# A change to a kernel

A Trainium2 kernel in raw Bass. Each change is traced through the code before it is run; then its result is given, and at the end why.

## The inputs

From the reference program:

~~~python
D_MODEL = 1024
BATCH = 1
SEQ = 256
DEPTH = 1
D_MIX = D_MODEL
LRU_WIDTH = D_MIX // 4
LRU_BLOCKS = 4
LRU_CONV = 4
LRU_C = 8.0
HG_HEADS = 4
HG_DK = 64
HG_DV = 64
HG_CHUNK = 64
ATT_HEADS = 8
ATT_HD = 64
MOBA_BLOCK = 256
MOBA_TOPK = 3
Q_BLOCK = 64
D_FF = 4 * D_MODEL
EPS = 1e-6
NEG = -1e30
TINY = 1e-30
SPLITS = (LRU_WIDTH, LRU_WIDTH,
          HG_HEADS * HG_DK, HG_HEADS * HG_DK, HG_HEADS * HG_DV, HG_HEADS * HG_DV,
          ATT_HEADS * ATT_HD, ATT_HEADS * ATT_HD, ATT_HEADS * ATT_HD)
D_IN = sum(SPLITS)
D_OUT_CAT = LRU_WIDTH + HG_HEADS * HG_DV + ATT_HEADS * ATT_HD
GLA_HEADS = 4
GLA_DK = 128
GLA_DV = 256
GLA_RANK = 16
GLA_TAU = 16.0
GLA_CHUNK = 64
GLA_QK = GLA_HEADS * GLA_DK
GLA_V = GLA_HEADS * GLA_DV
SGU_GROUPS = 8
SGU_CH = D_MODEL // SGU_GROUPS
SGU_W = SGU_GROUPS * SGU_CH
SGU_CHUNK = 128
PEER_HEADS = 8
PEER_NKEYS = 128
PEER_NEXP = PEER_NKEYS * PEER_NKEYS
PEER_DQ = 256
PEER_TOPK = 16
PEER_BLOCK = 128
IN_WIDTH = sum(IN_SIZES)
def setup_inputs(seed=0):
    out = dict(first_inputs(seed))
    for name, value in second_inputs(seed + 1).items():
        if name != "x":
            out[name + "_2"] = value
    return out
def setup_inputs(seed=0):
    import zlib
    import numpy as np
    out = dict(_drawn_inputs(seed))
    spreads = {}
    factors = {'lru_ba': 8.0,
     'lru_bx': 8.0,
     'hg_norm_w': 4.724,
     'lru_out_norm': 2.936,
     'b_ada_2': 4.011,
     'norm1_w_2': 8.0,
     'b_alpha_2': 8.0,
     'gla_norm_w_2': 8.0,
     'sgu_ln_w_2': 8.0,
     'sgu_ln_b_2': 8.0,
     'sgu_b_2': 8.0,
     'norm2_w_2': 8.0,
     'peer_w_q_2': 8.0,
     'peer_keys1_2': 8.0,
     'peer_keys2_2': 8.0,
     'peer_down_2': 8.0,
     'peer_up_2': 8.0,
     'final_norm_w_2': 2.818}
    for name, (base, spread) in spreads.items():
        noise = np.random.default_rng([zlib.crc32(name.encode()), seed]).standard_normal(out[name].shape)
        drawn = base * np.exp(spread * noise) if base else spread * noise
        out[name] = __import__('jax').numpy.asarray(drawn.astype(out[name].dtype))
    for name, factor in factors.items():
        out[name] = (out[name] * factor).astype(out[name].dtype)
    return out
~~~

## The kernel

This version passes the check below. Parts that the changes do not touch are left out, as marked.

~~~python
import concourse.bass as bass
from concourse import mybir
from concourse.alu_op_type import AluOpType as ALU
from contextlib import ExitStack
import numpy as np
F32 = mybir.dt.float32
F32R = mybir.dt.float32r
U32 = mybir.dt.uint32
BF16 = mybir.dt.bfloat16
ACT = mybir.ActivationFunctionType
AX = mybir.AxisListType
P = 128
D = 1024
T = 256
TT = T // P
KC = D // P
# ... lines 17 to 19 left out
R = 4
# ... lines 21 to 23 left out
T_IN_QK = T_IN_M + N_IN_M
T_WOUT = T_IN_QK + N_IN_F
T_FFN = T_WOUT + N_WOUT
T_IN2_F = T_FFN + 2 * N_FFN
T_IN2_M = T_IN2_F + N_IN2_F
T_WOUT2 = T_IN2_M + N_IN2_M
T_WQ = T_WOUT2 + N_WOUT2
T_PEER = T_WQ + N_WQ
T_UP = T_PEER + N_PEER
T_END = T_UP + N_PEER
HALF = N_PEER // 2
N_ADA = 48
ADA_FIRST = 40
ADA_IN_FFN = 9
GROUPS = ["mix_T", "in_M", "y_T", "wout", "mlp_T", "ffn", "in2_T", "m_sv", "m_su", "m_v", "m_r",
# ... lines 39 to 42 left out
def acc_freed(group, bank):
    before = GROUPS[:GROUPS.index(group)]
# ... lines 45 to 50 left out
    last = before[-1]
# ... lines 52 to 63 left out
    return ("turned_lo", turn(last[:-2], 4, bank + 1)) if last in TRANSPOSES else (READ_OUT[last], bank + 1)
def acc_filled(group, bank):
    before = GROUPS[:GROUPS.index(group)]
    n = sum(4 if g in TRANSPOSES else 3 for g in before) + bank + 1
# ... lines 68 to 72 left out
for _name, _n in [("mix", 8), ("mlp", 8), ("n1", 8), ("n2", 8), ("ygain", 8), ("bada", 32), ("c", 8),
# ... lines 74 to 77 left out
LEVELS = [1, 2, 4, 8, 16, 32, 64]
TOT_AT = {2: 0, 4: 256, 8: 384, 16: 448, 32: 480, 64: 496}
F_ORDER = [0, 1, 2, 3, 6, 7, 4, 5, 8, 12, 9, 13, 10, 14, 11, 15]
# ... lines 81 to 83 left out
IN2_BANKS = [0, 1, 4, 5]
def turn_bank(group, b):
    return 4 + b if group == "merged_T" else T_BANKS[b]
# ... lines 87 to 100 stand in the diff
    return ROOTS.index(name) + 1
class Steps:
    def __init__(self, eng, sem):
# ... lines 104 to 110 left out
def build(nc, x, stream, ada, cols, rows, lru_w, hgmask, causal, alibi, iota, walr, wup, sguw, keys, out):
    ctx = ExitStack()
    with ctx:
# ... lines 114 to 116 left out
        def S(name):
            if name not in sems:
                sems[name] = ctx.enter_context(nc.semaphore(name))
            return sems[name]
# ... lines 121 to 123 left out
        xhl = sb("xhl", [P, 2, KC, T], F32R)
# ... lines 125 to 134 left out
        xres = xs[:, :].rearrange("p (a d) -> p a d", a=TT)
# ... lines 136 to 152 left out
        xn = take(2048, TT, D)
# ... lines 154 to 184 left out
        mv, mr, mga, mgb, msu, msv = (take(2048, TT, D) for _ in range(6))
# ... lines 186 to 198 left out
        sgw = take(1024, 8, P)
# ... lines 200 to 208 left out
        ky = take(256, 2, P)
# ... lines 210 to 233 left out
        bank = [ctx.enter_context(nc.psum_tensor(f"bank{i}", [P, 512], F32)) for i in range(8)]
# ... lines 235 to 248 left out
        hi_done, lo_done, tile_used = S("hi_done"), S("lo_done"), S("tile_used")
        acc_ready = S("acc_ready")
# ... lines 251 to 253 left out
        def _(sp):
            def tile(slot, row, free):
                if free is not None:
                    sp.wait_ge(lo_done, free)
                sp.dma_start(raw[:, slot, :], stream[bass.ds(row, P), :]).then_inc(raw_full[slot], 16)
            tile(0, 0, None)
            x_halves = x.rearrange("p (a d) -> p a d", a=TT)
            sp.dma_start(xres[:, :, 0:512], x_halves[:, :, 0:512]).then_inc(S("x_in0"), 16)
            sp.dma_start(ident[:, :], iota[:, P:2 * P]).then_inc(S("ident_in"), 16)
            sp.dma_start(col[:, :], cols).then_inc(S("col_in"), 16)
            sp.dma_start(xres[:, :, 512:1024], x_halves[:, :, 512:1024]).then_inc(S("x_in1"), 16)
# ... lines 265 to 271 left out
            def ada_tile(n, row=None, free=None):
                if free is None and n >= R:
                    free = n - R + 1
                if free is not None:
                    sp.wait_ge(ada_used, free)
                src = ada[n * P:(n + 1) * P, :] if row is None else ada[bass.ds(row, P), :]
                sp.dma_start((adar if n < ADA_FIRST else adar2)[:, n % R, :], src).then_inc(ada_full[n % R], 16)
# ... lines 279 to 291 left out
            with sp.Fori(0, 6) as i:
                for u in range(R):
# ... lines 294 to 296 left out
                    ada_tile(n, i * (R * P) + n * P, i * R + (n - R + 1))
            ada_tile(ADA_FIRST - 1)
# ... lines 299 to 306 left out
            sp.dma_start(sgw.rearrange("p a b -> p (a b)"), sguw).then_inc(S("consts2_in"), 16)
            sp.dma_start(gla_w, rows[:, D:2 * D].to_broadcast([P, D])).then_inc(S("consts2_in"), 16)
            sp.dma_start(caus, causal).then_inc(S("consts2_in"), 16)
            with sp.Fori(0, (T_WOUT2 + 4 - T_IN2_F - 8) // R) as i:
# ... lines 311 to 313 left out
            for n in range(ADA_FIRST, ADA_FIRST + R):
                ada_tile(n)
            for n in range(T_WOUT2 + 4, T_WOUT2 + 8):
                tile(n % R, n * P, n - R + 1)
            for n in range(ADA_FIRST + R, ADA_FIRST + R + 4):
                ada_tile(n)
            for n in range(T_WQ, T_WQ + 8):
                tile(n % R, n * P, n - R + 1)
# ... lines 322 to 339 stand in the diff
            sp.dma_start(fin_g, g_spill).then_inc(S("last_in"), 16)
            sp.dma_start(fin_w, rows[:, 4 * D:5 * D].to_broadcast([P, D])).then_inc(S("last_in"), 16)
            with sp.Fori(0, (T_END - T_UP - HALF - 8) // R) as i:
                for u in range(R):
                    tile(u, i * (R * P) + (T_UP + HALF + 8 + u) * P, i * R + (T_UP + HALF + 8 - R + u + 1))
# ... lines 345 to 352 left out
        def _(pool):
# ... lines 354 to 357 left out
            def los(a, b):
                with pool.Fori(0, (b - a) // R) as i:
# ... lines 360 to 364 left out
            def rs(name, tt=None):
                a = 2 * (RS_AT + SS[name])
                return st[:, a:a + 2] if tt is None else st[:, a + tt:a + tt + 1]
            def root(sem, count, total, dst, scale):
# ... lines 369 to 371 left out
                nc.gpsimd.tensor_tensor(dst, dst, neghalf[:, 0:dst.shape[-1]], ALU.pow).then_inc(S("roots"), 1)
# ... lines 373 to 378 left out
            root(S("squares"), squared("mix"), s_(SS["mix"]), rs("mix"), 1.0 / D)
            for n in range(2, R):
                lo(n, n + 1)
            los(R, T_WOUT)
            root(S("hg_ss"), 1, hss, hrs, 1.0 / 64)
            lo(T_WOUT % R, T_WOUT + 1)
            root(S("squares"), squared("lru"), s_(SS["lru"]), rs("lru"), 1.0 / 256)
            los(T_WOUT + 1, T_WOUT + R + 2)
            root(S("squares"), squared("att"), s_(SS["att"]), rs("att"), 1.0 / 512)
            los(T_WOUT + R + 2, T_IN2_F + R - 1)
            for tt in range(TT):
                pool.wait_ge(S("both_sq"), tt + 1)
                nc.gpsimd.tensor_tensor(rs("n1", tt), rs("n1", tt), neghalf[:, 0:1], ALU.pow).then_inc(S("roots"), 1)
            root(S("squares"), squared("fin"), s_(SS["fin"]), rs("fin"), 1.0 / D)
            pool.wait_ge(S("in2_left"), 2)
            los(T_IN2_F + R - 1, T_IN2_M + 8 + R - 1)
            root(S("squares"), squared("sgv"), s_(SS["sgv"]), rs("sgv"), 1.0 / D)
            los(T_IN2_M + 8 + R - 1, T_IN2_M + 40 + R - 1)
            root(S("gla_ss"), 8, gss, grs, 1.0 / 256)
            los(T_IN2_M + 40 + R - 1, T_WQ + 1)
            root(S("squares"), squared("wq", 1), s_(SS["n2"])[:, 0:1], rs("n2", 0), 1.0 / D)
            part = s_(SS["n2"])[:, 1:2]
            pool.wait_ge(S("wq_sq"), 1)
            own(nc.gpsimd.tensor_scalar(part, in2_sq[:, 2:3], 1.0 / D, EPS, ALU.mult, ALU.add))
            pool.wait_ge(S("wq_sq"), 2)
            own.sync()
# ... lines 405 to 411 stand in the diff
                part, dst = s_(SS["last"])[:, tt:tt + 1], rs("out", tt)
                pool.wait_ge(S("last_sq"), 2 * tt + 1)
                own(nc.gpsimd.tensor_scalar(part, in2_sq[:, 2 * tt:2 * tt + 1], 1.0 / D, EPS, ALU.mult, ALU.add))
# ... lines 415 to 418 left out
                nc.gpsimd.tensor_tensor(dst, dst, neghalf[:, 0:1], ALU.pow).then_inc(S("roots"), 1)
        @block.scalar
        def _(act):
            def hi(slot, group, used):
                act.wait_ge(raw_full[slot], group * 16 + 16)
                if used is not None:
                    act.wait_ge(tile_used, used)
                nc.scalar.activation(whi[:, slot, :], raw[:, slot, :], ACT.Copy).then_inc(hi_done, 1)
            def his(a, b):
                with act.Fori(0, (b - a) // R) as i:
                    for u in range(R):
                        hi((a + u) % R, i + (a + u) // R, i * R + (a + u + 1 - R))
                upper_of(b - (b - a) % R, b)
            def upper_of(a, b):
                for n in range(a, b):
                    hi(n % R, n // R, n + 1 - R)
            own = Steps(act, S("act_steps"))
            def rs(name, tt):
                a = 2 * (RS_AT + SS[name]) + tt
                return st[:, a:a + 1]
# ... lines 439 to 443 left out
            def upper_among(group, gains, banks):
                for b in banks:
                    act.wait_ge(acc_ready, acc_filled(group, b))
                    for j in range(2):
                        k = 2 * b + j
                        last = nc.scalar.activation(xh[:, k, :], bank[T_BANKS[b]][:, j * T:(j + 1) * T], ACT.Copy,
                                                    scale=gains[:, k:k + 1])
# ... lines 451 to 485 left out
            nc.scalar.activation(tiny[:, 0:2], tiny[:, 0:2], ACT.Exp, scale=-1.0).then_inc(S("lam_exp"), 1)
# ... lines 487 to 491 left out
            act.wait_ge(S("in_f"), 4)
# ... lines 493 to 507 left out
            act.wait_ge(S("in_f"), 6)
            nc.scalar.activation(bank[7][:, :].rearrange("p (a b) -> p a b", a=2), zF[:, 6:8, :], ACT.Sigmoid)\
                .then_inc(S("f_sig"), 1)
            nc.scalar.activation(hk, zF[:, 6:8, :], ACT.Sigmoid, scale=-1.0).then_inc(S("k_sig"), 1)
            upper_of(R + 6, R + 8)
            act.wait_ge(S("in_f"), 8)
# ... lines 514 to 529 left out
            nc.scalar.activation(sg, zM[:, :, 256:512], ACT.Tanh, scale=0.5).then_inc(S("sg_tanh"), 1)
# ... lines 531 to 543 left out
            def head_pT(h):
                act.wait_ge(S("a_tr"), h + 1)
                if h >= 2:
                    act.wait_ge(S("a_o"), h - 1)
                nc.scalar.activation(pT[:, h % 2, :], bank[3 if h < 6 else h - 2][:, 0:384], ACT.Copy).then_inc(S("a_pT"), 1)
            def y_upper(b):
                act.wait_ge(acc_ready, acc_filled("y_T", b))
                for j in range(2):
                    k = 2 * b + j
                    last = nc.scalar.activation(xh[:, k, :], bank[Y_BANKS[b]][:, j * T:(j + 1) * T], ACT.Copy,
                                                scale=c_("ygain", k))
                last.then_inc(S("turned_hi"), 1)
            upper_of(T_IN_QK + 5, T_IN_QK + 6)
            head_exp(0)
            upper_of(T_IN_QK + 6, T_IN_QK + 7)
            head_exp(1)
            head_pT(0)
            upper_of(T_IN_QK + 7, T_WOUT)
            head_pT(1)
            head_exp(2)
            upper_of(T_WOUT, T_WOUT + 1)
            head_pT(2)
            act.wait_ge(S("lru_tr"), 1)
            for tt in range(TT):
                sums(bank[0][:, tt * T:(tt + 1) * T], tt, 256, hb, s_(SS["lru"]), S("squares"))
            head_exp(3)
            upper_of(T_WOUT + 1, T_WOUT + 2)
            head_pT(3)
            head_exp(4)
# ... lines 573 to 586 stand in the diff
                act.wait_ge(S("att_y"), tt + 1)
                act.wait_ge(S("squares"), squared("lru"))
                sums(y[:, tt, 512:1024], tt, 512, xn, s_(SS["att"]), S("squares"))
            for b in (2, 3):
                y_upper(b)
            upper_of(T_WOUT + R + 2, T_FFN + 2)
            upper_among("mlp_T", c_("mlp"), (0, 1))
            act.wait_ge(S("x1_done"), 3)
            sums(xres[:, 0, :], 0, D, xn, s_(SS["mlp"]), S("squares"))
            upper_of(T_FFN + 2, T_FFN + 3)
            upper_among("mlp_T", c_("mlp"), (2, 3))
            act.wait_ge(S("x1_done"), 4)
            sums(xres[:, 1, :], 1, D, xn, s_(SS["mlp"]), S("squares"))
            upper_of(T_FFN + 3, T_FFN + R)
            def unit(slot, used, n):
                act.wait_ge(tile_used, used)
# ... lines 603 to 630 left out
            for tt in range(TT):
                act.wait_ge(S("in2_sq"), 2 * tt + 2)
                act.wait_ge(S("roots"), rooted(f"in2{tt}"))
# ... lines 634 to 638 left out
            def read_out(group, tiles_end, dst, func, sum_to=None):
                for b in range(4):
                    if b < 3:
                        act.wait_ge(acc_ready, acc_filled(group, b))
                    else:
                        act.wait_ge(tile_used, tiles_end)
# ... lines 645 to 653 left out
            for tt in range(TT):
                nc.scalar.activation(xn[:, tt, :], msv[:, tt, :], ACT.Square, bias=s_(SS["sgm"])[:, tt:tt + 1],
                                     accum_out=s_(SS["sgv"])[:, tt:tt + 1]).then_inc(S("squares"), 1)
# ... lines 657 to 665 left out
            nc.scalar.activation(t3, t1, ACT.Exp, scale=-1.0 / 16).then_inc(S("g_dec"), 1)
            act.wait_ge(S("g_diffx"), 1)
            nc.scalar.activation(t1[:, :, 0:P], t1[:, :, 0:P], ACT.Exp, scale=-1.0 / 16)
            nc.scalar.activation(t1[:, :, P:T], tG[:, :, P:T], ACT.Exp, scale=1.0 / 16).then_inc(S("g_dec"), 1)
            his(T_IN2_M + 24 + 3, T_IN2_M + 32 + 3)
            act.wait_ge(S("r_out"), 4)
            nc.scalar.activation(xn, mr, ACT.Sigmoid).then_inc(S("r_sig"), 1)
            his(T_IN2_M + 32 + 3, T_IN2_M + 40 + 3)
            read_out("m_ga", T_IN2_M + 40, mga, ACT.Sigmoid)
            act.wait_ge(S("r_gated"), 1)
            act.wait_ge(S("gla_o"), 1)
            for tt in range(TT):
                for h in range(4):
                    nc.scalar.activation(xn[:, tt, h * T:(h + 1) * T],
                                         bank[4 + 2 * tt + h // 2][:, (h % 2) * T:(h % 2 + 1) * T], ACT.Square,
                                         accum_out=gss[:, 4 * tt + h:4 * tt + h + 1]).then_inc(S("gla_ss"), 1)
            upper_of(T_IN2_M + 40 + 3, T_WOUT2 + 2)
# ... lines 683 to 685 left out
            upper_of(T_WOUT2 + 2, T_WOUT2 + 3)
            act.wait_ge(tile_used, T_IN2_M + 48)
            nc.scalar.activation(bank[3][:, :], bank[3][:, :], ACT.Sigmoid).then_inc(S("gb_out"), 1)
            upper("merged_T", first=4)
            upper_of(T_WOUT2 + 3, T_WQ)
            upper_of(T_WQ, T_WQ + 1)
            act.wait_ge(S("x3_done"), 2)
            sums(xres[:, 0, :], 0, D, xn, s_(SS["n2"]), S("squares"))
            upper_of(T_WQ + 1, T_WQ + 2)
            for b in (2, 3):
                act.wait_ge(S("x3_done"), b + 1)
# ... lines 697 to 711 stand in the diff
            his(T_WQ + R, T_PEER + R)
            act.wait_ge(S("spilled"), 32)
            def expert_units(c, i):
                k = i * R if i is not None else 0
                if c < HALF:
                    act.wait_ge(tile_used, k + (T_PEER + c + 1))
# ... lines 718 to 725 left out
            with act.Fori(0, EXP_AT // R) as i:
# ... lines 727 to 730 left out
            with act.Fori(0, (HALF - EXP_AT) // R) as i:
# ... lines 732 to 734 left out
            with act.Fori(0, HALF // R) as i:
                for u in range(R):
                    expert_units(HALF + u, i)
            def expert_upper(c, i, ahead=True):
                k = i * R if i is not None else 0
                if not (c < R and i is None):
                    act.wait_ge(tile_used, k + (T_UP + c + 1 - R))
# ... lines 742 to 745 left out
                nc.scalar.activation(bank[5][:, 0:T], src, ACT.Copy).then_inc(S("u_hi"), 1)
# ... lines 747 to 762 left out
            for b in range(4):
                act.wait_ge(S("x4_done"), b + 1)
                at = (b // 2, slice((b % 2) * 512, (b % 2 + 1) * 512))
                nc.scalar.activation(last_sq[:, at[0], at[1]], xres[:, at[0], at[1]], ACT.Square,
                                     accum_out=in2_sq[:, b:b + 1]).then_inc(S("last_sq"), 1)
                if b == 1:
                    act.wait_ge(S("fin_weighted"), 2)
                    act.wait_ge(S("roots"), rooted("last0"))
# ... lines 771 to 773 left out
            act.wait_ge(S("roots"), rooted("last1"))
# ... lines 775 to 777 left out
        def _(pe):
            def f_tile(slot, count, dst, turned=None, ks=range(KC)):
                pe.wait_ge(lo_done, count)
                for k in ks:
                    if turned and k % 2 == 0:
                        pe.wait_ge(S("turned_lo"), turn(turned, 4, k // 2 + 1))
# ... lines 784 to 787 left out
                if KC - 1 in ks:
                    last.then_inc(tile_used, 1)
# ... lines 790 to 795 left out
            def f_tile_wide(slot, count, dst, turned=None):
                pe.wait_ge(lo_done, count)
                for k in range(KC):
                    if turned and k % 2 == 0:
                        pe.wait_ge(S("turned_lo"), turn(turned, 4, k // 2 + 1))
# ... lines 801 to 804 left out
                    else:
                        nc.tensor.matmul(dst[:, 0:T], l_, xh[:, k, :], start=False, stop=False)
                        nc.tensor.matmul(dst, h_, xhl[:, :, k, :], start=False, stop=True).then_inc(tile_used, 1)
            def m_tile(slot, count, ah, al, group=None, start=False, final=False, banks=range(4),
# ... lines 809 to 811 left out
                for b in banks:
# ... lines 813 to 821 left out
                    if used and b == banks[-1]:
                        last.then_inc(tile_used, 1)
                    elif final:
                        last.then_inc(acc_ready, 1)
            def m_group(a, group, turned=None, before=lambda k: None, within={}):
                for k in range(KC):
                    before(k)
                    if turned and k % 2 == 0:
                        pe.wait_ge(S("turned_lo"), turn(turned, 4, k // 2 + 1))
                    def part(**kw):
                        m_tile((a + k) % R, a + k + 1, xh[:, k, :], xl[:, k, :], group if k == 0 else None,
                               final=(k == KC - 1), **kw)
                    if k in within:
                        part(banks=(0, 1), used=False)
                        within[k]()
                        part(banks=(2, 3))
                    else:
                        part()
            def m_group_by_banks(a, group, late, turned=None, before=lambda k: None, within={}, ahead=lambda b, k: None,
                                 order=range(4)):
                def tile(k, **kw):
                    m_tile((a + k) % R, a + k + 1, xh[:, k, :], xl[:, k, :], final=(k == KC - 1), **kw)
                for k in range(KC - late):
                    before(k)
                    if turned and k % 2 == 0:
                        pe.wait_ge(S("turned_lo"), turn(turned, 4, k // 2 + 1))
# ... lines 848 to 854 left out
                for b in order:
                    for k in range(KC - late, KC):
                        if turned and b == 0 and k % 2 == 0:
                            pe.wait_ge(S("turned_lo"), turn(turned, 4, k // 2 + 1))
                        ahead(b, k)
                        tile(k, banks=(b,), used=b == 3)
            def turn_of(group, src, ready, tt, bs):
                for b in bs:
                    read = 2 * tt + b // 2
                    pe.wait_ge(S(ready), (X1_ORDER.index(read) if group == "mlp_T" else read) + 1)
# ... lines 865 to 869 left out
                        last = nc.tensor.transpose(bank[turn_bank(group, b)][:, j * T + tt * P:j * T + (tt + 1) * P],
                                                   src[:, tt, k * P:(k + 1) * P], ident[:, :])
                    if tt:
# ... lines 873 to 887 stand in the diff
                        for j in range(2):
                            k = 2 * b + j
                            last = nc.tensor.transpose(bank[first + b][:, j * T + tt * P:j * T + (tt + 1) * P],
# ... lines 891 to 902 left out
            for b in range(4):
                if b == 2:
                    warm_up(4)
                pe.wait_ge(S(f"x_in{b // 2}"), 16)
                for tt in range(TT):
                    for j in range(2):
                        k = 2 * b + j
                        last = nc.tensor.transpose(bank[b][:, j * T + tt * P:j * T + (tt + 1) * P],
                                                   xres[:, tt, k * P:(k + 1) * P], ident[:, :])
                last.then_inc(acc_ready, 1)
            def lru_gates():
                pe.wait_ge(S("consts1_in"), 64)
                pe.wait_ge(S("xc_done"), 1)
                for g in range(2):
                    for c in range(2):
                        for b in range(2):
                            ps = slice(64 * b, 64 * b + 64)
                            last = nc.tensor.matmul(bank[2 + g][ps, c * T:(c + 1) * T], lw[ps, 2 * g + c, :],
                                                    xc[ps, c, :], start=True, stop=True)
                last.then_inc(S("lru_gates"), 1)
            def level_scores(n):
                pe.wait_ge(S("h_qk"), n + 1)
                if n == 0:
                    pe.wait_ge(S("in_f"), N_IN_F)
                elif n < 6:
# ... lines 928 to 950 stand in the diff
                    last = nc.tensor.transpose(bank[7][:, tt * P:(tt + 1) * P],
                                               st[:, 2 * (RS_AT + SS["mix"]) + tt:2 * (RS_AT + SS["mix"]) + tt + 1]
                                               .to_broadcast([P, P]), ident[:, :])
                last.then_inc(S("mix_row"), 1)
            for n in range(N_IN_F):
                if n >= 2:
                    pe.wait_ge(S("in_f"), n - 1)
                if n == 1:
                    f_tile(n, n + 1, bank[5][:, 0:T], ks=range(KC // 2))
                    mix_row()
                    f_tile(n, n + 1, bank[5][:, 0:T], ks=range(KC // 2, KC))
                else:
                    f_tile(n % R, n + 1, bank[4 + n % 2][:, 0:T], None if n else "mix")
                if n == 4:
                    lru_gates()
            m_group(T_IN_M, "in_M",
                    before=lambda k: level_scores(k - 1) if k else None, within={KC - 1: lambda: level_scores(7)})
# ... lines 968 to 977 left out
            def a_scores(h):
                ps = slice(64 * (h % 2), 64 * (h % 2) + 64)
                pe.wait_ge(S("in_f"), N_IN_F + 4 * (h // 2 // 2) + 2 * (h // 2 % 2) + 2)
# ... lines 981 to 1029 left out
            def qk_tile(n):
                if n >= 2:
                    pe.wait_ge(S("in_f"), N_IN_F + n - 1)
# ... lines 1033 to 1110 left out
            for tt in range(TT):
                for b in range(4):
# ... lines 1113 to 1116 left out
                    for j in range(2):
                        k = 2 * b + j
                        last = nc.tensor.transpose(bank[IN2_BANKS[b]][:, j * T + tt * P:j * T + (tt + 1) * P],
                                                   xn[:, tt, k * P:(k + 1) * P], ident[:, :])
# ... lines 1121 to 1141 left out
            m_group(T_IN2_M, "m_sv")
            pe.wait_ge(S("alr_out"), 1)
            for h in range(4):
                last = nc.tensor.matmul(bank[6 + h // 2][:, (h % 2) * T:(h % 2 + 1) * T], wupt[:, h * P:(h + 1) * P],
                                        alT, start=True, stop=True)
# ... lines 1147 to 1161 stand in the diff
                for h in range(4):
                    last = nc.tensor.matmul(bank[4 + tt][:, h * P:(h + 1) * P], t3[:, h, tt * P:(tt + 1) * P],
                                            t2[:, h, tt * P:(tt + 1) * P], start=True, stop=True)
# ... lines 1165 to 1169 left out
            m_group(T_IN2_M + 32, "m_ga")
# ... lines 1171 to 1180 left out
            m_group_by_banks(T_IN2_M + 40, "m_gb", 2)
# ... lines 1182 to 1186 left out
            m_group_by_banks(T_WOUT2, "wout2", 2, "merged", before=go_turn_rest)
# ... lines 1188 to 1194 left out
                f_tile_wide((T_WQ + n) % R, T_WQ + n + 1, bank[4 + n][:, :], None if n else "wq")
# ... lines 1196 to 1202 left out
            pe.wait_ge(S("keys_in"), 16)
# ... lines 1204 to 1276 left out
        def _(v):
            own = Steps(v, S("dve_steps"))
            tst, tsc, ttt, stt = nc.vector.tensor_tensor, nc.vector.tensor_scalar, nc.vector.tensor_tensor, \
                nc.vector.scalar_tensor_tensor
            def rs(name, tt):
                a = 2 * (RS_AT + SS[name]) + tt
                return st[:, a:a + 1]
            def turned(name, gains, first=0, banks=range(4), at=range(8)):
                for b in banks:
                    v.wait_ge(S("turned_hi"), turn(name, 4, b + 1))
# ... lines 1287 to 1294 left out
                    last.then_inc(S("turned_lo"), 1)
# ... lines 1296 to 1304 left out
            def turned_among(name, gains, banks):
                for b in banks:
                    v.wait_ge(S("turned_hi"), turn(name, 4, b + 1))
# ... lines 1308 to 1311 left out
                    last.then_inc(S("turned_lo"), 1)
            def ada_tile(n):
                g, m = n // 4, n % 4
                acc_ = bank[7 if n < R else 6 if n < ADA_FIRST else 4][:, :]
                w_ = (adar if n < ADA_FIRST else adar2)[:, n % R, :]
                v.wait_ge(ada_full[n % R], 16 * (n // R + 1))
                if n:
                    v.wait_ge(ada_used, n)
                if g in (8, 9) and m == 3:
                    v.wait_ge(S("ada_cols"), g - 7)
                for j in range(2):
                    k = 2 * m + j
                    src = w_[:, j * 512:(j + 1) * 512]
                    if k == 0:
                        ins = tsc(acc_, src, sil[:, 0:1], None, ALU.mult)
                    else:
                        ins = stt(ada_sum(g) if k == KC - 1 else acc_, src, sil[:, k:k + 1], acc_, ALU.mult, ALU.add)
                    if j:
                        ins.then_inc(ada_used, 1)
                    else:
                        own(ins)
                        own.sync()
# ... lines 1334 to 1338 left out
            def filled(group, b, tiles_end):
                if b < 3:
                    v.wait_ge(acc_ready, acc_filled(group, b))
                else:
                    v.wait_ge(tile_used, tiles_end)
# ... lines 1344 to 1349 left out
            def in_f(n):
                v.wait_ge(tile_used, n + 1 if n < N_IN_F else T_IN_QK + n - N_IN_F + 1)
                k = F_ORDER[n]
                d_, src = zF[:, k, :], bank[4 + n % 2][:, 0:T]
                stt(d_, src, 0.125 if k in (8, 9, 10, 11) else 1.0, mix_r, ALU.mult, ALU.mult)\
                    .then_inc(S("in_f"), 1)
            def chunks(a, n, dst, done):
                with v.Fori(0, n // 2) as i:
                    for u in range(2):
                        v.wait_ge(tile_used, i * 2 + (a + u + 1))
# ... lines 1360 to 1370 left out
            def conv_tap(j):
                for c in range(2):
                    to = bank[1][:, c * T + 3 - j:(c + 1) * T]
# ... lines 1374 to 1392 left out
            v.wait_ge(S("in_f"), 2)
# ... lines 1394 to 1421 left out
            tsc(c8, acc, -8.0, None, ALU.mult).then_inc(S("c8_done"), 1)
# ... lines 1423 to 1452 left out
            v.wait_ge(S("h_sc"), 2)
# ... lines 1454 to 1460 left out
            for n in range(1, 8):
                v.wait_ge(S("h_sc"), 2 * n + 2)
# ... lines 1463 to 1480 left out
            for odd in range(2):
                v.wait_ge(S("h_sc"), 17 + odd)
# ... lines 1483 to 1495 left out
            def y_lower(b):
                v.wait_ge(S("turned_hi"), turn("y", 4, b + 1))
# ... lines 1498 to 1501 left out
                last.then_inc(S("turned_lo"), 1)
# ... lines 1503 to 1512 left out
            in_f(11)
# ... lines 1514 to 1521 left out
            in_f(12)
# ... lines 1523 to 1526 left out
            in_f(13)
            v.wait_ge(S("roots"), rooted("hg"))
# ... lines 1529 to 1533 left out
            v.wait_ge(S("roots"), rooted("lru"))
            for tt in range(TT):
                last = tsc(y[:, tt, 0:256], bank[0][:, tt * T:(tt + 1) * T], rs("lru", tt), None, ALU.mult)
# ... lines 1537 to 1545 stand in the diff
            own(nc.vector.reciprocal(prs, psm)); own.sync()
            v.wait_ge(S("a_o"), 8)
            for tt in range(TT):
# ... lines 1549 to 1551 left out
                    ALU.mult).then_inc(S("att_y"), 1)
            v.wait_ge(S("att_y"), 2)
            ada_tile(4)
# ... lines 1555 to 1565 stand in the diff
            def x1_add(n):
                filled("wout", n, T_FFN)
                b = X1_ORDER[n]
# ... lines 1569 to 1576 left out
            v.wait_ge(S("squares"), squared("mlp"))
            inv = st[:, 2 * (RS_AT + SS["mlp"]):2 * (RS_AT + SS["mlp"]) + 2]
            own(tsc(inv, s_(SS["mlp"]), 1.0 / D, EPS, ALU.mult, ALU.add)); own.sync()
            own(nc.vector.reciprocal(inv, inv)); own.sync()
            for i in range(N_FFN):
                v.wait_ge(S("ffn_act"), i + 1)
                if i >= 2:
                    v.wait_ge(tile_used, T_FFN + 2 * i - 1)
                ttt(ul[:, i % 2, :], bank[4 + i % 2][:, T:2 * T], uh[:, i % 2, :].bitcast(F32), ALU.subtract)\
                    .then_inc(S("ffn_lo"), 1)
                if i < ADA_FIRST - ADA_IN_FFN:
                    ada_tile(ADA_IN_FFN + i)
# ... lines 1589 to 1594 left out
            def x2_add(tt):
                for b in (2 * tt, 2 * tt + 1):
                    filled("ffn", b, T_IN2_F)
                    stt(x_half(b), bank[b][:, :], rs("mlp", tt), x_half(b), ALU.mult, ALU.add).then_inc(S("x2_done"), 1)
# ... lines 1599 to 1602 left out
            def both_squares(tt):
                v.wait_ge(S("squares"), squared("fin", tt + 1))
# ... lines 1605 to 1610 left out
            def left_half(tt):
                v.wait_ge(S("roots"), rooted(f"in2{tt}"))
                tsc(xn[:, tt, 0:512], bank[2 * tt][:, :], rs("n1", tt), None, ALU.mult).then_inc(S("in2_left"), 1)
# ... lines 1614 to 1627 left out
            def fin_scale(tt):
                stt(xres[:, tt, :], xres[:, tt, :], rs("fin", tt), tmp, ALU.mult, ALU.mult).then_inc(S("fin_done"), 1)
            def in2_f(n):
                v.wait_ge(tile_used, T_IN2_F + n + 1)
                nc.vector.tensor_reduce(qk[:, n, :], bank[2 + n % 2][:, :].rearrange("p (a t) -> p t a", a=2), AX.X,
                                        ALU.add).then_inc(S("qk_out"), 1)
            v.wait_ge(S("roots"), rooted("fin"))
# ... lines 1635 to 1648 left out
            stt(gain[:, 8:16], mod[:, 24:32], 1.0, c_("n2"), ALU.add, ALU.mult).then_inc(S("gain_set"), 1)
# ... lines 1650 to 1666 left out
            tsc(s_(SS["sgm"]), s_(SS["sgm"]), -1.0 / D, None, ALU.mult).then_inc(S("sg_mean"), 1)
            v.wait_ge(S("consts2_in"), 96)
            ttt(sgw, sgw, caus.unsqueeze(1).to_broadcast([P, 8, P]), ALU.mult).then_inc(S("sgw_masked"), 1)
            v.wait_ge(S("roots"), rooted("sgv"))
            v.wait_ge(S("sg_mean"), 1)
            for tt in range(TT):
                own(stt(msv[:, tt, :], msv[:, tt, :], s_(SS["sgm"])[:, tt:tt + 1], rw[:, 0, :], ALU.add, ALU.mult))
                own.sync()
                stt(msv[:, tt, :], msv[:, tt, :], rs("sgv", tt), rw[:, 1, :], ALU.mult, ALU.add).then_inc(S("sv_done"), 1)
# ... lines 1676 to 1693 left out
            for tt in range(TT):
                for g in range(8):
                    if g % 4 == 0:
                        v.wait_ge(S("sgu_mm"), 2 * tt + g // 4 + 1)
# ... lines 1698 to 1711 left out
            ttt(mr, mr, xn, ALU.mult).then_inc(S("r_gated"), 1)
# ... lines 1713 to 1716 left out
            v.wait_ge(S("roots"), rooted("gla"))
# ... lines 1718 to 1725 left out
            for b in range(4):
                tt, cs = b // 2, slice((b % 2) * 512, (b % 2 + 1) * 512)
# ... lines 1728 to 1731 left out
            v.wait_ge(S("turned_lo"), turn("merged", 4, 1))
            v.wait_ge(S("gate1_done"), 2)
            for n in range(ADA_FIRST, ADA_FIRST + 2):
                ada_tile(n)
            turned("merged", None, first=4, banks=(2, 3))
            for n in range(ADA_FIRST + 2, N_ADA):
                ada_tile(n)
            for b in range(4):
                filled("wout2", b, T_WQ)
                own(ttt(bank[b][:, :], bank[b][:, :], gate1[:, (b % 2) * 512:(b % 2 + 1) * 512], ALU.mult))
# ... lines 1742 to 1747 stand in the diff
            v.wait_ge(S("gain_set"), 2)
            turned_shifted("wq_T", "wq", gain[:, 8:16], mod[:, 16:24], range(4))
            for g in (10, 11):
                gate_row(g, gate2, "gate2_b").then_inc(S("gate2_done"), 1)
            chunks(T_WQ, 16, pq, S("pq_out"))
# ... lines 1753 to 1777 left out
            for a1, a2, dst in ((v1, v2, cand), (i1, i2, cidx)):
                for a in range(8):
                    n = 16 // (a + 1)
                    at = PAIRS.index((a, 0))
                    own(ttt(dst[:, :, at:at + n], a1[:, :, a:a + 1].to_broadcast([P, 16, n]), a2[:, :, 0:n], ALU.add))
                at = PAIRS.index((8, 0))
# ... lines 1784 to 1792 left out
            for tt in range(TT):
                ls = slice(8 * tt, 8 * tt + 8)
                e4 = eqs.rearrange("p (l k) n -> p l k n", l=8)
                for l in range(0, 8, 2):
                    hits = [bank[j][:, 0:8 * NPAIR].rearrange("p (k n) -> p k n", n=NPAIR) for j in range(4)]
                    for j in range(4):
                        ks = slice(8 * (j % 2), 8 * (j % 2) + 8)
# ... lines 1800 to 1802 left out
                    for j in range(4):
                        ks = slice(8 * (j % 2), 8 * (j % 2) + 8)
# ... lines 1805 to 1859 left out
            def summed(c, i):
                k = 0 if i is None else i * 12
                v.wait_ge(tile_used, k + (T_PEER + HALF + c + 1))
# ... lines 1863 to 1908 left out
            for b in range(4):
# ... lines 1910 to 1912 left out
                ttt(xres[:, tt, cs], xres[:, tt, cs], bank[b][:, :], ALU.add).then_inc(S("x4_done"), 1)
                v.wait_ge(S("x4_done"), b + 1)
                ttt(fin_t[:, tt, cs], xres[:, tt, cs], fin_w[:, cs], ALU.mult).then_inc(S("fin_weighted"), 1)
            v.wait_ge(S("fin_weighted"), 4)
            v.wait_ge(S("roots"), rooted("last1"))
            tsc(fin_o[:, 1, 0:512], fin_t[:, 1, 0:512], rs("out", 1), None, ALU.mult).then_inc(S("out_left"), 1)
# ... lines 1919 to 1928 left out
def kernel(**inputs):
# ... lines 1930 to 1933 left out
    at = np.cumsum([0, 512, 512, 1024, 1024, 16, 1024, 1024, 1024, 1024])
    q2, k2, v2, r2, alr, su, sv, ga, gb = (w_in2[:, at[j]:at[j + 1]] for j in range(9))
    in_f = list(f_tiles(np.concatenate([w_in[:, 0:1024], w_in[:, 1536:2560]], 1))[F_ORDER])
# ... lines 1937 to 1992 left out
~~~

## The check

Each version is built for the chip and then run in the instruction-level simulator with its race detector on. The run must end, and the outputs must be finite and agree with the reference within bounds. A version can fail by a data race, a semaphore race, a deadlock, NaN or inf, wrong values, a read of memory that it has not written, or a refusal by the build. The simulator fills memory that was never written with NaN and refuses most reads of bytes that still belong to an earlier tile.

## Change 1, to the kernel above

~~~diff
--- before.py
+++ after.py
@@ -87,14 +87,11 @@
 PAIRS = [(a, b) for a in range(16) for b in range(16) if (a + 1) * (b + 1) <= 16]
 NPAIR = len(PAIRS)
 TURNS = ["mix", "y", "mlp", "in2", "merged", "wq"]
-SCALED = ["wq"]
 SQUARES = ["mix", "lru", "att", "mlp", "fin", "sgv", "wq"]
 ROOTS = ["mix", "hg", "lru", "att", "in20", "in21", "fin", "sgv", "gla", "wq0", "wq1",
          "last0", "last1"]
 def turn(name, per, n):
     return per * TURNS.index(name) + n
-def scaled_at(name, n):
-    return 2 * SCALED.index(name) + n
 def squared(name, n=2):
     return 2 * SQUARES.index(name) + n
 def rooted(name):
@@ -322,18 +319,20 @@
                 if n == T_WQ + 2:
                     sp.wait_ge(S("ada_rows"), 2)
                     sp.dma_start(gate2, rows[:, 6 * D:7 * D].to_broadcast([P, D])).then_inc(S("gate2_b"), 16)
-            sp.wait_ge(S("unturned"), scaled_at("wq", 2))
+            sp.wait_ge(S("wq_right"), 1)
             sp.wait_ge(S("wq_left"), 1)
             sp.dma_start(x_spill, xs[:, :]).then_inc(S("spilled"), 16)
             sp.wait_ge(S("gate2_done"), 2)
             sp.dma_start(g_spill, gate2).then_inc(S("spilled"), 16)
+            for n in range(T_WQ + 8, T_WQ + 8 + R):
+                tile(n % R, n * P, n - R + 1)
+            sp.wait_ge(S("turned_lo"), turn("wq", 4, 4))
+            sp.dma_start(ky.rearrange("p a b -> p (a b)"), keys).then_inc(S("keys_in"), 16)
             sp.wait_ge(S("spilled"), 32)
             sp.dma_start(iot, iota[:, 0:P]).then_inc(S("iota_in"), 16)
-            sp.wait_ge(S("turned_lo"), turn("wq", 4, 4))
-            sp.dma_start(ky.rearrange("p a b -> p (a b)"), keys).then_inc(S("keys_in"), 16)
-            with sp.Fori(0, (T_UP + HALF - T_WQ) // R) as i:
+            with sp.Fori(0, (T_UP + HALF - T_WQ) // R - 1) as i:
                 for u in range(R):
-                    tile(u, i * (R * P) + (T_WQ + 8 + u) * P, i * R + (T_WQ + 8 - R + u + 1))
+                    tile(u, i * (R * P) + (T_WQ + 8 + R + u) * P, i * R + (T_WQ + 8 + u + 1))
             sp.wait_ge(S("weighted"), 2 + N_PEER // 2)
             sp.dma_start(xs[:, :], x_spill).then_inc(S("last_in"), 16)
             sp.wait_ge(S("u_lo"), HALF)
@@ -405,7 +404,7 @@
             own(nc.gpsimd.tensor_scalar(rs("n2", 1), in2_sq[:, 3:4], 1.0 / D, part, ALU.mult, ALU.add))
             own.sync()
             nc.gpsimd.tensor_tensor(rs("n2", 1), rs("n2", 1), neghalf[:, 0:1], ALU.pow).then_inc(S("roots"), 1)
-            pool.wait_ge(S("unturned"), scaled_at("wq", 2))
+            pool.wait_ge(S("wq_right"), 1)
             pool.wait_ge(S("wq_left"), 1)
             los(T_WQ + 1, T_END)
             for tt in range(TT):
@@ -573,14 +572,14 @@
             upper_of(T_WOUT + 2, T_WOUT + 3)
             head_pT(4)
             head_exp(5)
-            upper_of(T_WOUT + 3, T_WOUT + 4)
             y_upper(0)
             y_upper(1)
+            upper_of(T_WOUT + 3, T_WOUT + 4)
             head_pT(5)
             head_exp(6)
             head_exp(7)
+            head_pT(6)
             upper_of(T_WOUT + 4, T_WOUT + 5)
-            head_pT(6)
             head_pT(7)
             upper_of(T_WOUT + 5, T_WOUT + 6)
             for tt in range(TT):
@@ -697,15 +696,10 @@
                 half = slice((b % 2) * 512, (b % 2 + 1) * 512)
                 nc.scalar.activation(xn[:, 1, half], xres[:, 1, half], ACT.Square, accum_out=in2_sq[:, b:b + 1])\
                     .then_inc(S("wq_sq"), 1)
-                if b == 2:
-                    act.wait_ge(S("roots"), rooted("wq0"))
-                    act.wait_ge(S("squares"), squared("wq", 1))
-                    nc.scalar.activation(xn[:, 0, :], xres[:, 0, :], ACT.Copy, scale=rs("n2", 0))\
-                        .then_inc(S("unturned"), 1)
             act.wait_ge(S("wq_sq"), 2)
             act.wait_ge(S("roots"), rooted("wq1"))
             nc.scalar.activation(xn[:, 1, 512:1024], xres[:, 1, 512:1024], ACT.Copy, scale=rs("n2", 1))\
-                .then_inc(S("unturned"), 1)
+                .then_inc(S("wq_right"), 1)
             act.wait_ge(S("gain_set"), 2)
             upper_shifted("wq_T", gain[:, 8:16], mod[:, 16:24], 2, range(4))
             upper_of(T_WQ + 2, T_WQ + R)
@@ -873,15 +867,10 @@
                         last.then_inc(acc_ready, 1)
             def transposes(group, name, src, first=0, tts=range(TT)):
                 for tt in tts:
-                    if name == "mix":
-                        pe.wait_ge(S(f"x_in{tt}"), 16)
-                    elif name == "wq" and tt:
-                        pe.wait_ge(S("wq_left"), 1)
-                    else:
-                        pe.wait_ge(S("unturned"), scaled_at(name, tt + 1))
+                    pe.wait_ge(S("wq_left" if tt else "wq_first"), 1)
                     for b in range(4):
-                        if name == "wq" and tt and b == 2:
-                            pe.wait_ge(S("unturned"), scaled_at(name, 2))
+                        if tt and b == 2:
+                            pe.wait_ge(S("wq_right"), 1)
                         freed = acc_freed(group, b)
                         if freed and tt == 0:
                             pe.wait_ge(S(freed[0]), freed[1])
@@ -928,23 +917,28 @@
                     pe.wait_ge(S("h_acc"), 2 * n)
                 elif n == 8:
                     pe.wait_ge(S("in_m"), 4)
-                for odd in range(2):
-                    ps = slice(64 * odd, 64 * odd + 64)
+                sides = [slice(64 * odd, 64 * odd + 64) for odd in range(2)]
+                if n == 8:
                     for c in range(2):
-                        if n == 8:
+                        for odd, ps in enumerate(sides):
                             last = nc.tensor.matmul(bank[(7, 3)[odd]][:, c * P:(c + 1) * P], hk[ps, c, 0:P],
                                                     hq[ps, c, P:T], start=True, stop=True)
-                            continue
-                        h = P if n < 6 else LEVELS[n - 1]
-                        for tt in range(TT):
-                            dst, at = (2 * tt + c) * P, tt * P
-                            for a in range(0, P, 2 * h):
-                                ks = slice(at + a, at + a + h)
-                                qs = ks if h == P else slice(at + a + h, at + a + 2 * h)
-                                to = slice(dst, dst + P) if h == P else slice(dst + a + h, dst + a + 2 * h)
+                            if c:
+                                last.then_inc(S("h_sc"), 1)
+                    return
+                h = P if n < 6 else LEVELS[n - 1]
+                for c in range(2):
+                    for tt in range(TT):
+                        dst, at = (2 * tt + c) * P, tt * P
+                        for a in range(0, P, 2 * h):
+                            ks = slice(at + a, at + a + h)
+                            qs = ks if h == P else slice(at + a + h, at + a + 2 * h)
+                            to = slice(dst, dst + P) if h == P else slice(dst + a + h, dst + a + 2 * h)
+                            for odd, ps in enumerate(sides):
                                 last = nc.tensor.matmul(bank[4 + odd][a:a + h, to], hk[ps, c, ks], hq[ps, c, qs],
                                                         start=True, stop=True)
-                    last.then_inc(S("h_sc"), 1)
+                                if c and tt and a + 2 * h >= P:
+                                    last.then_inc(S("h_sc"), 1)
             def mix_row():
                 pe.wait_ge(S("roots"), rooted("mix"))
                 for tt in range(TT):
@@ -1147,15 +1141,18 @@
             last.then_inc(S("z_mm"), 1)
             m_group(T_IN2_M + 8, "m_su")
             m_group(T_IN2_M + 16, "m_v")
-            pe.wait_ge(S("sgw_masked"), 1)
-            pe.wait_ge(S("sv_done"), 2)
-            for tt in range(TT):
-                for g in range(8):
-                    last = nc.tensor.matmul(bank[4 + 2 * tt + g // 4][:, (g % 4) * P:(g % 4 + 1) * P], sgw[:, g, :],
-                                            msv[:, tt, g * P:(g + 1) * P], start=True, stop=True)
-                    if g % 4 == 3:
-                        last.then_inc(S("sgu_mm"), 1)
-            m_group(T_IN2_M + 24, "m_r")
+            def sgu_products(k):
+                if k != 1:
+                    return
+                pe.wait_ge(S("sgw_masked"), 1)
+                pe.wait_ge(S("sv_done"), 2)
+                for tt in range(TT):
+                    for g in range(8):
+                        last = nc.tensor.matmul(bank[4 + 2 * tt + g // 4][:, (g % 4) * P:(g % 4 + 1) * P], sgw[:, g, :],
+                                                msv[:, tt, g * P:(g + 1) * P], start=True, stop=True)
+                        if g % 4 == 3:
+                            last.then_inc(S("sgu_mm"), 1)
+            m_group(T_IN2_M + 24, "m_r", before=sgu_products)
             pe.wait_ge(S("sgu_done"), 4)
             pe.wait_ge(S("g_qk"), 2)
             for tt in range(TT):
@@ -1537,9 +1534,9 @@
             last.then_inc(S("y_ready"), 1)
             in_f(14)
             a_soft(5)
-            in_f(15)
             y_lower(0)
             y_lower(1)
+            in_f(15)
             a_soft(6)
             a_soft(7)
             v.wait_ge(S("a_exp"), 8)
@@ -1555,11 +1552,10 @@
             v.wait_ge(S("roots"), rooted("att"))
             for tt in range(TT):
                 tsc(y[:, tt, 512:1024], y[:, tt, 512:1024], rs("att", tt), None, ALU.mult).then_inc(S("y_ready"), 1)
-            for n in range(5, 7):
-                ada_tile(n)
+            ada_tile(5)
             y_lower(2)
             y_lower(3)
-            for n in range(7, ADA_IN_FFN):
+            for n in range(6, ADA_IN_FFN):
                 ada_tile(n)
             def x_half(b):
                 return xres[:, b // 2, (b % 2) * 512:(b % 2 + 1) * 512]
@@ -1742,6 +1738,9 @@
                 own.sync()
                 xv = xres[:, b // 2, (b % 2) * 512:(b % 2 + 1) * 512]
                 ttt(xv, xv, bank[b][:, :], ALU.add).then_inc(S("x3_done"), 1)
+            v.wait_ge(S("squares"), squared("wq", 1))
+            v.wait_ge(S("roots"), rooted("wq0"))
+            tsc(xn[:, 0, :], xres[:, 0, :], rs("n2", 0), None, ALU.mult).then_inc(S("wq_first"), 1)
             v.wait_ge(S("wq_sq"), 2)
             v.wait_ge(S("roots"), rooted("wq1"))
             tsc(xn[:, 1, 0:512], xres[:, 1, 0:512], rs("n2", 1), None, ALU.mult).then_inc(S("wq_left"), 1)
~~~

### Trace

1. Hunks in diff order.
 - `SCALED`/`scaled_at` are removed.
 - SP: the `unturned` wait becomes `wq_right`. Four stream tiles move ahead of the keys load, keys go ahead of `wait_ge(S("spilled"), 32)`, and the tile loop loses a trip.
 - Pool: the `unturned` wait becomes `wq_right`.
 - ACT: `y_upper(0)`/`(1)` go ahead of `upper_of(T_WOUT + 3, ...)`, and `head_pT(6)` goes ahead of `upper_of(T_WOUT + 4, ...)`. The copy of `xn[:, 0, :]` is removed, and the right half now signals `wq_right`.
 - PE: `transposes` waits on `wq_first`/`wq_left`/`wq_right`. `level_scores` interleaves its two sides. The SGU products move to k=1 of `m_r`.
 - DVE: `y_lower(0)`/`(1)` go before `in_f(15)`, `ada_tile(6)` goes after `y_lower(3)`, and a new `tsc` writes `xn[:, 0, :]` and signals `wq_first`.

2. SP tile arithmetic. The unrolled tiles T_WQ+8..T_WQ+11 wait for `lo_done` at T_WQ+5..T_WQ+8, the old first trip's numbers. The new trip 0, u=0 loads T_WQ+12 with wait T_WQ+9, which is n-R+1. With one trip fewer and a start R later, the last tile is the same. Slots agree because the old loop already put T_WQ+8 in slot 0. No tile is skipped or doubled.

3. Can SP block itself by waiting for `lo_done` T_WQ+8 before issuing keys? That count needs Pool's lower halves through T_WQ+7, which need ACT's upper halves, the last of them waiting for `tile_used` T_WQ+4. The PE runs the first wide tiles before `pe.wait_ge(S("keys_in"), 16)`. `chunks(T_WQ, 16, pq, ...)` on DVE comes after `gate2_done`, which SP has already passed, and no printed line there needs keys or iota. ACT's `spilled` wait is met by DMAs issued earlier. No cycle is visible.

4. Keys no longer follow the `spilled` 32 wait. Could `ky` lie on bytes still being spilled (`xs` or `gate2`)? `ky = take(256, 2, P)` has its own wait, `turned_lo` for wq; `iot` keeps the spilled wait. The offsets behind `take` are left out, so overlap is not shown. The Trainium skill's DMA page says ordering comes from the completion semaphore. This stays a residual risk.

5. New DVE copy: `v.wait_ge(S("squares"), squared("wq", 1))` is 2*6+1 = 13. ACT's `sums(xres[:, 0, :], 0, D, xn, ...)` uses `xn` as scratch and raises squares to 13 at completion, so the WAW on `xn[:, 0, :]` is ordered. The RAW on `xres[:, 0, :]`, written by DVE at b=0,1, needs a completion, since the skill's VectorE page says program order alone does not make it safe. ACT waited `x3_done` 2 before that sum, so squares 13 carries it. `rs("n2", 0)` comes from Pool under `roots`, waited as `rooted("wq0")`. A [P,1] fp32 scalar on SBUF operands is legal.

6. Does the DVE wait form a loop? Pool's wq0 root follows the lower half of T_WQ, whose upper half ACT does before the sum. ACT then squares b=2,3 after `x3_done` 3 and 4, which DVE signalled before its new wait. wq1 needs `wq_sq` 2. Nothing there waits on `wq_first`; that chain drains.

7. Waits that left with the ACT copy: roots wq0 and squares 13, both now on DVE. ACT still waits `wq_sq` 2 and roots wq1 before rewriting `xn[:, 1, 512:1024]`, and it had waited `x3_done` 4. SP's spill is ordered after all `xres` writes through `wq_right`. The new `xres` read precedes `wq_left` on the FIFO DVE, so the later overwrite is behind it.

8. PE `transposes`: tt=0 waits `wq_first`; tt=1, b=0,1 waits `wq_left`; b=2 waits `wq_right`. These match the three writers. The removed mix branch: mix has its inline loop on `x_in0/x_in1`, and `scaled_at` knew only wq, so the generic form serves wq. The `freed` bank waits remain.

9. `level_scores` counts. n=0..5: h=128, a=0 only, and `a + 256 >= 128` at c=1, tt=1 gives one increment per side. n=6: h=32, a=0 gives 64 (no) and a=64 gives 128 (yes). n=7: h=64, a=0 gives 128. Each level adds 2, so `2 * n + 2` holds. At n=8, counts 17 and 18 follow c=1 of banks 7 and 3, matching `17 + odd`. Interleaved row tiles at partitions 0 and 64 now overlap. The PSUM page forbids different row tiles in one bank at once, but they write banks 4 and 5 (or 7 and 3), which closes it. Every matmul has `start=True, stop=True`, so no partial sum is lost.

10. SGU at k=1: `m_group` calls `before(k)`, so tile 0 of `m_r` goes first and now needs `m_v` read from banks 0–3. If an engine waited on `sgu_mm` before reading `m_v`, that would hang; those read-out lines are left out. Products go to banks 4–7 while `m_r` accumulates in 0–3, so no partial sum is touched. `sgu_done` is still waited after the group.

11. `y_lower(0)` before `in_f(15)`: is there a PE action ahead of the y transposes that needs `in_f` 16? `a_scores(6)` waits 8+4+2+2 = 16; `a_scores(5)` needs 14; `qk_tile(7)` needs 14. So a hang requires `a_scores(6)` ahead of the first y transposes. The PE order is left out. The ACT list puts `y_upper` before `head_exp(6)`, compatible with the safe order. `y_lower` needs `y_ready` work already done before `in_f(14)`.

12. `head_pT(6)` earlier: it needs `a_tr` 7 and `a_o` 5. Its old predecessor waited `tile_used` T_WOUT+1, so the PE already takes wout tile 0 before head 6's output product. That tile needs `turned_lo` from `y_lower(0)`, now earlier. `upper_of(T_WOUT + 3, ...)` only waits `tile_used` T_WOUT; no printed y transpose depends on it.

13. `ada_tile(6)` after `y_lower(3)`: `ada_used` keeps its order 5, 6, 7. SP's load of ada 10 waits `ada_used` 7, so stream tiles behind it may be delayed; their placement is left out.

14. Weighing: all printed counts and orders hold. The riskiest new access is DVE's write of `xn[:, 0, :]`, closed by `v.wait_ge(S("squares"), squared("wq", 1))`. Residual risks are a hang around `in_f(15)` or `m_v`, then an overlap of `ky` with a spill source. None is shown, so a pass is expected.

Verdict before the run: it passes the check (chance of passing: 77 in 100).

### Result

The version failed with a data race.

~~~text
RaceCondition: Single-core race (core 0)
WRITE(xhl) without proper synchronization with prior op READ(xhl) which is PE instruction #644, but this WRITE is only synchronized with PE instructions through #637.
Prior Instruction I-2778 :  PE Matmult out=[dt.float32@bank5_set:[[512, 128], [1, 256]]] in=[dt.float32r@xhl_set:[[4096, 128], [1, 256]], dt.float32r@wlo_set+3072:[[4096, 128], [1, 128]]] start_tensor_calc=False stop_tensor_calc=False tile_size=(128, 128) tile_position=(0, 0) 
Current Instruction I-988 : ACT Activation wait:S[acc_ready]>=8 out=[dt.float32r@xhl_set:[[4096, 128], [1, 256]]] in=[dt.float32@bank0_set:[[512, 128], [1, 256]], 0, dt.float32@col_set+32:[[108, 128], [1, 1]], 0] func=ActivationFunctionType.Copy 
~~~

## Trying a fix

The message sets ACT's write of `xhl` from bank 0, waiting for `acc_ready` 8, against PE #644, which reads `xhl` at k=0 with `wlo` into bank 5. ACT is ordered only behind PE #637. `acc_filled("y_T", 0)` is 4+3+1 = 8, so the writer is `y_upper(0)`; the reader is likely query/key tile 7, the last user of the mix operand. Before the change, `upper_of(T_WOUT + 3, T_WOUT + 4)` came first, and its wait for `tile_used` T_WOUT+4-R = T_WOUT covered that tile. Moving it below `y_upper(1)` removed the cover. `y_lower(0)` likewise lost the same count from `in_f(15)`. A repair must put T_WOUT before `y_upper(0)`; one ACT wait there also covers `y_lower` through `turned_hi`, and keeps both reorderings.

~~~diff
--- before.py
+++ after.py
@@ -573,4 +573,5 @@
             head_pT(4)
             head_exp(5)
+            act.wait_ge(tile_used, T_WOUT)
             y_upper(0)
             y_upper(1)
~~~

The last query/key tile finishes before ACT overwrites `xh`, and `turned_hi` carries that order to DVE's write of `xl`. The wait stood at the same point of ACT's order before the change, inside `upper_of`; `qk_tile(7)` needs `in_f` 14, which DVE raises before `y_lower(0)`, so no cycle is seen. A later fault may have been hidden: the earlier `ky` load may overlap a spill source, and the delayed `ada_tile(6)` may hold back SP. A pass is more likely. Chance of passing: 80 in 100.

The patched version passed the check.

The run confirms that `act.wait_ge(tile_used, T_WOUT)` cures the fault and that the feared hang, `ky` overlap and `ada_tile(6)` delay did not fail this check; the patched version was not run on a chip. It gives up `y_upper` overlapping the last query/key tile, the overlap that raced. Both reorderings stay. That `turned_hi` covers `y_lower` fits the pass. Naming the reader as tile 7 rested on left-out lines, as "likely" admits; bank 5 and the fourth slot of `wlo` in the message fit that tile, and ACT's earlier wait for T_WOUT-1 already covered the query/key tiles before it.

## Why change 1 failed

A reused operand may be overwritten only after its last reader has completed. On the PE that completion is `tile_used`, which `f_tile` raises on its last matmul, and the Trainium skill's TensorE page says matmuls complete in program order. Before the change, a wait inside a stream copy protected `y_upper`.

A chip would be exposed too: ACT and the PE run independently, and no wait orders this write after that read. No run on a chip is shown.

The trace in hindsight. Step 12 went wrong. It computed the right number, "`upper_of(T_WOUT + 3, ...)` only waits `tile_used` T_WOUT", and dismissed it because "no printed y transpose depends on it". The transposes were the wrong consumer to ask about. The moved `y_upper` writes `xh[:, k, :]`, which the qk tiles read, so the question was which wait had kept that write behind the last read. The call left in front, `upper_of(T_WOUT + 2, ...)`, gives T_WOUT-1, one tile short, and `acc_filled` waits for a y transpose, which covers only what the PE issued before it. The message's #637 shows that the read at #644 was not covered.

Step 11 looked at `in_f(15)` for a hang alone and did not ask what its wait protected. Its word "compatible" for ACT's order holds against a hang: the patched version keeps `y_upper` before `head_exp(6)` and `y_lower` before `in_f(15)`, and passes. It says nothing of the write to `xhl`.

Step 14's "all printed counts and orders hold" fell with these two. The counts in steps 2, 5 and 9 stand.

To carry over. When a reorder moves a call that contains a wait past a call that overwrites a reused buffer, work out the moved wait's count and check that another wait still covers the last reader of that buffer.
